# A change to a kernel

A Trainium2 kernel in Tile. Each change is traced through the code before it is run; then its result is given, and at the end why.

## The inputs

From the reference program:

~~~python
D_MODEL = 1024
BATCH = 1
SEQ = 256
DEPTH = 1
A_HEADS = 8
A_HEAD_DIM = 64
IDX_HEADS = 8
IDX_DIM = 64
TOPK_MAX = 256
B_HEADS = 8
Q_LORA = 384
KV_LORA = 256
QK_NOPE = 64
QK_ROPE = 32
V_DIM = 64
ROPE_THETA = 10000.0
Q_BLOCK = 128
N_EXPERTS = 32
TOP_K = 4
D_FF = 1024
SWIGLU_LIMIT = 7.0
SWIGLU_ALPHA = 1.702
DN_ALPHA = (2 * DEPTH) ** 0.25
DN_BETA = (8 * DEPTH) ** -0.25
LN_EPS = 1e-5
RMS_EPS = 1e-6
A_WIDTH = A_HEADS * A_HEAD_DIM
B_WIDTH = B_HEADS * V_DIM
SPLITS = (A_WIDTH, A_WIDTH, A_WIDTH, IDX_HEADS * IDX_DIM, IDX_DIM, IDX_HEADS,
          Q_LORA, KV_LORA, QK_ROPE, 2 * D_MODEL)
D_IN = sum(SPLITS)
kernel_name = "hybrid_dsa_mla_gated_moe_deepnorm"
_drawn_inputs = setup_inputs
def setup_inputs(seed: int = 0) -> dict:
    key = jax.random.key(seed)
    ks = jax.random.split(key, 24)
    f32 = jnp.float32
    L = DEPTH
    def nrm(k, shape, scale):
        return jax.random.normal(k, shape, f32) * scale
    x = nrm(ks[0], (BATCH, SEQ, D_MODEL), 1.0)
    start = jax.random.randint(ks[1], (BATCH, 1), 0, 4096, dtype=jnp.int32)
    positions = start + jnp.arange(SEQ, dtype=jnp.int32)[None, :]
    return {
        "x": x,
        "positions": positions,
        "w_in": nrm(ks[2], (L, D_MODEL, D_IN), D_MODEL ** -0.5),
        "b_gate": nrm(ks[3], (L, 2 * D_MODEL), 0.1),
        "rms_cq": 1.0 + nrm(ks[4], (L, Q_LORA), 0.01),
        "rms_ckv": 1.0 + nrm(ks[5], (L, KV_LORA), 0.01),
        "w_uq": nrm(ks[6], (L, Q_LORA, B_HEADS * (QK_NOPE + QK_ROPE)), Q_LORA ** -0.5),
        "w_ukv": nrm(ks[7], (L, KV_LORA, B_HEADS * (QK_NOPE + V_DIM)), KV_LORA ** -0.5),
        "w_o_a": nrm(ks[8], (L, A_WIDTH, D_MODEL), A_WIDTH ** -0.5),
        "w_o_b": nrm(ks[9], (L, B_WIDTH, D_MODEL), B_WIDTH ** -0.5),
        "w_out": nrm(ks[10], (L, D_MODEL, D_MODEL), D_MODEL ** -0.5 * DN_BETA),
        "ln1_g": 1.0 + nrm(ks[11], (L, D_MODEL), 0.01),
        "ln1_b": nrm(ks[12], (L, D_MODEL), 0.01),
        "w_router": nrm(ks[13], (L, D_MODEL, N_EXPERTS), D_MODEL ** -0.5),
        "b_router": nrm(ks[14], (L, N_EXPERTS), 0.01),
        "w_up": nrm(ks[15], (L, N_EXPERTS, D_MODEL, 2 * D_FF), D_MODEL ** -0.5),
        "b_up": nrm(ks[16], (L, N_EXPERTS, 2 * D_FF), 0.01),
        "w_down": nrm(ks[17], (L, N_EXPERTS, D_FF, D_MODEL), D_FF ** -0.5 * DN_BETA),
        "b_down": nrm(ks[18], (L, N_EXPERTS, D_MODEL), 0.01),
        "ln2_g": 1.0 + nrm(ks[19], (L, D_MODEL), 0.01),
        "ln2_b": nrm(ks[20], (L, D_MODEL), 0.01),
    }
def setup_inputs(seed=0):
    import zlib
    import numpy as np
    out = dict(_drawn_inputs(seed))
    spreads = {}
    factors = {'b_gate': 4.568,
     'rms_cq': 8.0,
     'rms_ckv': 8.0,
     'ln1_b': 2.691,
     'b_router': 3.155,
     'b_up': 8.0,
     'b_down': 8.0,
     'ln2_g': 5.675,
     'ln2_b': 5.898}
    for name, (base, spread) in spreads.items():
        noise = np.random.default_rng([zlib.crc32(name.encode()), seed]).standard_normal(out[name].shape)
        drawn = base * np.exp(spread * noise) if base else spread * noise
        out[name] = __import__('jax').numpy.asarray(drawn.astype(out[name].dtype))
    for name, factor in factors.items():
        out[name] = (out[name] * factor).astype(out[name].dtype)
    return out
~~~

## The kernel

This version passes the check below. Parts that the changes do not touch are left out, as marked.

~~~python
import math
from contextlib import ExitStack, nullcontext
import concourse.bass as bass
import concourse.tile as tile
from concourse import mybir
from concourse.bass import ds
from concourse.masks import make_identity
from concourse._compat import with_exitstack
F32 = mybir.dt.float32
F32R = mybir.dt.float32r
BF16 = mybir.dt.bfloat16
EN = mybir.EngineType
I32 = mybir.dt.int32
AF = mybir.ActivationFunctionType
OP = mybir.AluOpType
AX = mybir.AxisListType
PSUM = bass.MemoryType.PSUM
P = 128
D = 1024
T = 256
NT = T // P
KD = D // P
AH, AD = 8, 64
NSEL = 64
BH, QL, KVL, NOPE, ROPE, VD = 8, 384, 256, 64, 32, 64
NE, TOPK, FF = 32, 4, 1024
# ... lines 27 to 33 left out
NEG = -3.0e38
BIG = 1.0e30
# ... lines 36 to 50 left out
def decoder_layer(ctx: ExitStack, tc: tile.TileContext, A, dbg=None):
    nc = tc.nc
    te, ve, se, ge, sy = nc.tensor, nc.vector, nc.scalar, nc.gpsimd, nc.sync
    cst = ctx.enter_context(tc.tile_pool(name="cst", bufs=1))
    ring1 = ctx.enter_context(tc.tile_pool(name="ring1", bufs=NR1))
    ps4 = ctx.enter_context(tc.tile_pool(name="ps4", bufs=2, space=PSUM))
    ps2 = ctx.enter_context(tc.tile_pool(name="ps2", bufs=2, space=PSUM))
    ps1 = ctx.enter_context(tc.tile_pool(name="ps1", bufs=2, space=PSUM))
    def pair():
        return ps4.tile([P, 2, 512], F32, name="pair")
    def bank():
        return ps2.tile([P, 512], F32, name="bank")
    def misc():
        return ps1.tile([P, 512], F32, name="misc")
    turn, seq, once = [0], [ring1], []
    def slot(dtype=F32):
        if once:
            return once.pop()
        turn[0] += 1
        pool = seq[(turn[0] - 1) % len(seq)]
        return pool.tile([P, 2048], dtype, name="w", tag="x" if pool.name == "ringx" else "w")
    def rings(*pools):
        turn[0] = 0
        seq[:] = [p for p, n in pools for _ in range(n)]
    def dump(name, ap):
        if dbg is not None and name in dbg:
            sy.dma_start(dbg[name], ap)
    pre = tc.alloc_tile_pool(name="pre", bufs=1)
    src = tc.alloc_tile_pool(name="src", bufs=1)
    work = tc.alloc_tile_pool(name="work", bufs=2)
    att = tc.alloc_tile_pool(name="att", bufs=1)
    soon = tc.alloc_tile_pool(name="soon", bufs=1)
    xt = slot().rearrange("p (k t) -> p k t", k=KD)
    w0 = slot()
# ... lines 85 to 98 left out
    def load(i, k, n=2048):
        if i == 0:
            t = w0
        else:
            t = slot()
            sy.dma_start(t[:, :n], A["w_pre"][i][:, :n])
        return t[:, :n].rearrange("p (k c) -> p k c", k=k)
    xh = src.tile([P, KD, T], F32R, name="xh")
    xl = src.tile([P, KD, T], F32R, name="xl")
    flip, spare, aside = [0], [], [int(i) for i in POOL.split()]
    def part(w, a, k, to=None):
        if spare:
            hi, lo = spare[flip[0] % len(spare) if to is None else to]
# ... lines 112 to 116 left out
        se.copy(hi, w[:, a])
        (ge if flip[0] in aside else ve).tensor_sub(lo, w[:, a], hi.bitcast(F32))
        return [t.rearrange("p (k c) -> p k c", k=k) for t in (hi, lo)]
    def split(src, hi, lo):
        se.copy(hi, src)
        ve.tensor_sub(lo, src, hi.bitcast(F32))
    def mm3(out, lhs, rhs, start, stop):
        te.matmul(out, lhs[0], rhs[0], start=start, stop=False)
        te.matmul(out, lhs[0], rhs[1], start=False, stop=False)
        te.matmul(out, lhs[1], rhs[0], start=False, stop=stop)
    def mm8(out, lhs, rhs, n=KD):
        for k in range(n):
            te.matmul(out, lhs(k), rhs(k), start=(k == 0), stop=(k == n - 1))
    ident = cst.tile([P, P], F32, name="ident")
    make_identity(nc, ident)
    ones = cst.tile([P, P], F32, name="ones")
    ve.memset(ones, 1.0)
    tri = cst.tile([P, 2, P], BF16, name="tri")
    ve.memset(tri[:, 1], 1.0)
    ge.affine_select(out=tri[:, 0], in_=tri[:, 1], pattern=[[1, P]], compare_op=OP.is_gt, fill=0.0,
# ... lines 137 to 143 left out
    se.activation(warm, mhalf[:, 0:1], AF.Sin)
# ... lines 145 to 148 left out
    idle = misc()
    for _ in range(20):
        te.matmul(idle[:, :P], ones, ones, start=True, stop=True)
    vecT = cst.tile([P, 21], F32, name="vecT")
    pv = misc()
    te.transpose(pv[:, :21], vecs, ident[:21, :21])
    ve.tensor_copy(vecT, pv[:, :21])
    def xproj(out, w):
        for k in range(KD):
            mm3(out, (w[0][:, k], w[1][:, k]), (xh[:, k], xl[:, k]), k == 0, k == KD - 1)
# ... lines 159 to 174 left out
    def scores(b, S, q, k):
        big = pair().rearrange("p a (r t) -> p r a t", t=T)
        for r in range(4):
            te.matmul(big[:, r // 2, r % 2, :S], q(r)[:, b * P:(b + 1) * P], k(r)[:, :S], start=True, stop=True)
# ... lines 179 to 195 left out
    held = {}
    def half_proj(i, a):
        if a == 0:
            held[i] = bank().rearrange("p (a t) -> p a t", a=2), load(i, 2)
        ps, w = held[i]
        xproj(ps[:, a], part(w, a, KD))
        return ps
    def keys_first():
        for a in range(2):
            ps = half_proj(0, a)
        se.copy(kr_in, ps[:, 1:2])
        held["ki"] = ps
    def rotary_tables():
# ... lines 209 to 211 left out
        ve.tensor_scalar(ang[:, 0], pos, cc[:, 0:1], None, op0=OP.mult)
        ve.tensor_scalar(ang[:, 1], pos, cc[:, 1:2], None, op0=OP.mult)
        rn = tmp2[:, 0:2]
        ve.tensor_scalar(rn, ang, 1.0 / (2 * math.pi), MAGIC, op0=OP.mult, op1=OP.add)
        ve.tensor_scalar(rn, rn, MAGIC, None, op0=OP.subtract)
        for c in (C1, C2, C3):
            ve.scalar_tensor_tensor(ang, rn, -c, ang, op0=OP.mult, op1=OP.add)
        rc = tmp2[:, 2:4]
        ve.tensor_scalar(rn, ang, HALF_PI, -2 * math.pi, op0=OP.is_gt, op1=OP.mult)
        ve.scalar_tensor_tensor(rc, ang, HALF_PI, rn, op0=OP.add, op1=OP.add)
        for i, (src, j) in enumerate(((rc, 0), (ang, 0), (rc, 1), (ang, 1))):
            d = tr_[:, i] if i < 2 else trb[:, i - 2, 0]
            ve.tensor_scalar(d, src[:, j], PI_IN, -PI_IN, op0=OP.min, op1=OP.max)
            se.activation(d, d, AF.Sin)
            if i % 2:
                ve.tensor_scalar(d, d, cc[:, 2:3], None, op0=OP.mult)
    def indexer_key():
        rope(held["ki"][:, 0:1], 1, tab_a(1), [(kim, (slice(0, P), slice(0, 1)))])
    def rope_key():
# ... lines 231 to 233 left out
        for c in range(2):
            hs = slice(64 - 64 * c, 96 - 64 * c)
            se.copy(kbv[hs, :, c], kr[hs, None, :].to_broadcast([32, 4, T]))
        wiT = work.tile([64, T], F32, name="wiT", tag="sq")
        ve.tensor_scalar(wiT[32:40], kr_in[32:40, 0], 8 ** -0.5, None, op0=OP.mult)
        pt = misc()
        for b in range(NT):
            te.transpose(pt[:, 8 * b:8 * b + 8], wiT[32:40, b * P:(b + 1) * P], ident[32:40, 32:40])
# ... lines 242 to 246 left out
    def causal():
        for b in range(NT):
            ge.memset(cbias[b], 0.0)
            ge.affine_select(out=cbias[b], in_=cbias[b], pattern=[[-1, (b + 1) * P]], compare_op=OP.is_ge,
                             fill=-BIG, base=b * P, channel_multiplier=1)
# ... lines 252 to 260 left out
    def index_scores(b, g):
        S = (b + 1) * P
# ... lines 263 to 265 left out
        bg = scores(b, S, lambda r: qi[rows_of(r), r // 2], lambda r: kim[rows_of(r), 0])
        rel = work.tile([P, 4, T], F32, name="rel", tag="pr", bufs=4)
        se.activation(rel[:, :, :S].rearrange("p (r a) t -> p r a t", a=2), bg[:, :, :, :S], AF.Relu,
                      scale=AD ** -0.5)
        for r in range(4):
            hd = 4 * g + r
            if hd == 0:
                ve.tensor_scalar(sc[:, :S], rel[:, r, :S], wi[:, b, 0:1], None, op0=OP.mult)
            else:
                ve.scalar_tensor_tensor(sc[:, :S], rel[:, r, :S], wi[:, b, hd:hd + 1], sc[:, :S],
                                        op0=OP.mult, op1=OP.add)
    def selection(b):
        S = (b + 1) * P
        sc = held["sc", b]
        ge.affine_select(out=sc[:, :S], in_=sc[:, :S], pattern=[[-1, S]], compare_op=OP.is_ge,
                         fill=NEG, base=b * P, channel_multiplier=1)
        for _ in range(NSEL // 8):
            m8 = work.tile([P, 8], F32, name="m8")
            ve.max(out=m8, in_=sc[:, :S])
            ve.match_replace(out=sc[:, :S], in_to_replace=m8, in_values=sc[:, :S], imm_value=NEG)
        ve.tensor_scalar(mbias[b], sc[:, :S], -2.9e38, -BIG, op0=OP.is_gt, op1=OP.mult)
        ge.affine_select(out=mbias[b], in_=mbias[b], pattern=[[-1, S]], compare_op=OP.is_ge,
                         fill=-BIG, base=b * P, channel_multiplier=1)
    def square(i):
        for b in range(NT):
            j = 0 if i < 3 else 1
            te.matmul(held["ss"][:, 2 * b + j:2 * b + j + 1], held["sq", i][:, b * P:(b + 1) * P], ones[:, 0:1],
                      start=(i == 0 and b == 0), stop=(i == 4 and b == 1))
    def latent(i):
        if i == 0:
            held["ss"] = misc()
        if i % 2 == 0:
            held["lat"] = load(3 + i // 2, 2) if i < 4 else load(5, 1, 1024)
        ps = bank()
        xproj(ps[:, :T], part(held["lat"], i % 2, KD))
        sq = held["sq", i] = work.tile([P, T], F32, name="sq")
        se.activation(sq, ps[:, :T], AF.Square)
        g = vecT[:, 16 + i:17 + i]
        se.activation(ch[:, i], ps[:, :T], AF.Copy, scale=g)
        ve.scalar_tensor_tensor(cl[:, i], ps[:, :T], g, ch[:, i].bitcast(F32), op0=OP.mult, op1=OP.subtract)
        if i:
            square(i - 1)
    def latent_norms():
        square(4)
        ssv = held["ss"][:, :4].rearrange("p (b j) -> p b j", b=NT)
        for j, n in enumerate((QL, KVL)):
            ve.tensor_scalar(rs[:, :, j], ssv[:, :, j], 1.0 / n, RMS_EPS, op0=OP.mult, op1=OP.add)
        rsf = rs.rearrange("p b j -> p (b j)")
        rsqrt(rsf, rsf)
        ve.tensor_scalar(qsc[:, :, 0], rs[:, :, 0], (NOPE + ROPE) ** -0.5, None, op0=OP.mult)
        ve.tensor_scalar(qsc[:, :, 1], rs[:, :, 0], -((NOPE + ROPE) ** -0.5), None, op0=OP.mult)
        dg = held["dg"] = soon.tile([P, NT, P], F32, name="dg")
        for b in range(NT):
            ve.tensor_scalar(dg[:, b], ident, rs[:, b, 1:2], None, op0=OP.mult)
    def key_norms():
        pk = misc()
        te.matmul(pk[:, :T], ones, held["dg"].rearrange("p b t -> p (b t)"), start=True, stop=True)
        se.copy(rsk, pk[:, :T])
    def query_b(g, i):
# ... lines 325 to 327 left out
        ps = bank().rearrange("p (a t) -> p a t", a=2)
# ... lines 329 to 333 left out
    def key_b(g):
# ... lines 335 to 337 left out
        ps = bank().rearrange("p (a t) -> p a t", a=2)
# ... lines 339 to 346 left out
    def value_b(b):
        if b == 0:
            held["vb"] = att.tile([P, NT, 512], F32, name="vb", tag="v", bufs=2)
        ps = bank()
# ... lines 351 to 353 left out
        se.activation(held["vb"][:, b, :], ps, AF.Copy, scale=rs[:, b, 1:2])
    def values_a():
        held["va"] = va = att.tile([P, NT, 512], F32, name="va", tag="v", bufs=2)
        pv = [bank() for _ in range(NT)]
        for i in range(2):
            wv = load(13 + i, 2)
            for j in range(2):
                w = part(wv, j, 2)
                for b in range(NT):
                    for k2 in range(2):
                        k = 4 * i + 2 * j + k2
                        sl = slice(b * P, (b + 1) * P)
                        mm3(pv[b], (xh[:, k, sl], xl[:, k, sl]), (w[0][:, k2], w[1][:, k2]), k == 0, k == KD - 1)
        for b in range(NT):
            se.copy(va[:, b], pv[b])
    def softmax(name, b, q, k, bias, scale):
        S = (b + 1) * P
        bg = scores(b, S, q, k)
        pr = held[name] = work.tile([P, 4, T], F32, name="pr", bufs=4)
        st = work.tile([P, 4, 4], F32, name="st")
        for r in range(4):
            ve.tensor_tensor_reduce(out=pr[:, r, :S], in0=bg[:, r // 2, r % 2, :S], in1=bias[b], scale=1.0,
                                    scalar=-3.0e38, op0=OP.add, op1=OP.max, accum_out=st[:, 0, r:r + 1])
        pos_sc, neg_sc = scale
        ve.tensor_scalar(st[:, 1], st[:, 0], neg_sc, None, op0=OP.mult)
        for r in range(4):
            se.activation(pr[:, r, :S], pr[:, r, :S], AF.Exp, bias=st[:, 1, r:r + 1], scale=pos_sc,
# ... lines 381 to 387 stand in the diff
                (AD ** -0.5, -(AD ** -0.5)))
    def softmax_b(g, b):
        softmax(("b", g, b), b, lambda r: held["qb", 2 * g + r // 2][:, r % 2], lambda r: kbm[:, 4 * g + r], cbias,
                (qsc[:, b, 0:1], qsc[:, b, 1:2]))
    def turned(br, g, b):
        if g == b == 0:
            held["to", br] = [att.tile([P, 10, T], F32, name="pT0", tag="p0")[:, :8], att.tile([P, 8, P], F32, name="pT1", tag="p1"),
                              pre.tile([P, 4, T], F32R, name=br + "h"), pre.tile([P, 4, T], F32R, name=br + "l")]
        p0, p1 = held["to", br][:2]
        for c in range(b + 1):
            pt = misc().rearrange("p (r t) -> p r t", r=4)
            for r in range(4):
                te.transpose(pt[:, r, :], held[br, g, b][:, r, c * P:(c + 1) * P], ident)
            dst = p0[:, 4 * g:4 * g + 4, b * P:(b + 1) * P] if c == 0 else p1[:, 4 * g:4 * g + 4, :]
            (se.copy if c else ve.tensor_copy)(dst, pt)
    def mixed(br, j):
        p0, p1, oh, ol = held["to", br]
        v = held["v" + br]
        po = bank()
# ... lines 407 to 412 left out
    def gates(j, a):
        if a == 0:
            held["g", j] = bank().rearrange("p (a t) -> p a t", a=2), pre.tile([P, 2, T], F32, name="gT", bufs=KD), load(16 + j + j // 2, 2)
        ps, gT, w = held["g", j]
        xproj(ps[:, a], part(w, a, KD))
        se.activation(gT[:, a], ps[:, a], AF.Sigmoid, bias=vecT[:, 8 * a + j:8 * a + j + 1])
# ... lines 419 to 450 left out
    per = ctx.enter_context(tc.tile_pool(name="per", bufs=1, reuse_waits="tile", side="right"))
    moe = ctx.enter_context(tc.tile_pool(name="moe", bufs=1, reuse_waits="tile", side="right"))
    ring2 = ctx.enter_context(tc.tile_pool(name="ring2", bufs=NR2, reuse_waits="tile", side="right"))
    ringx = ctx.enter_context(tc.tile_pool(name="ringx", bufs=NRX, reuse_waits="tile", side="right"))
# ... lines 455 to 457 left out
    spare.append(pieces(per.tile([P, 2, 1024], F32R, name="sh", tag="h")))
    lnv = per.tile([96, P], F32, name="lnv")
    for n in range(3):
        sy.dma_start(lnv[32 * n:32 * n + 32], A["norms"])
    br = per.tile([NE, 1], F32, name="br")
    sy.dma_start(br, A["b_router"].rearrange("(a b) -> a b", b=1))
    brd = per.tile([NE, NE], F32, name="brd")
    ve.tensor_scalar(brd, ident[:NE, :NE], br, None, op0=OP.mult)
    wr = per.tile([P, KD, NE], F32, name="wr")
    sy.dma_start(wr, A["w_router"].rearrange("(k p) e -> p k e", p=P))
    def bias_parts(name, g, out):
        rows = A["b_" + name].rearrange("e (c n) -> (e c) n", n=512)
        raw = per.tile([96, 512], F32, name="braw")
        for i in range(3):
            sy.dma_start(raw[32 * i:32 * i + 32], rows[32 * g:32 * g + 32])
        if name == "up":
            ge.tensor_scalar(raw, raw, cc[:96, 3:4], None, op0=OP.add)
        three_parts(raw, out)
    def three_parts(raw, out):
        ge.tensor_copy(out, raw)
        ge.tensor_sub(raw, raw, out)
        for i in (1, 2):
            ge.tensor_copy(out[32 * i:32 * i + 32], raw[32 * i:32 * i + 32])
        ge.tensor_sub(raw[64:], raw[64:], out[64:])
        ge.tensor_copy(out[64:], raw[64:])
    bup = {}
    bdn = per.tile([96, 2, 512], BF16, name="bdown")
    def next_bup(g):
        bup[g] = per.tile([96, 512], BF16, name="bup", bufs=2)
        bias_parts("up", g, bup[g])
    lnp = per.tile([96, P], BF16, name="lnp")
# ... lines 489 to 494 stand in the diff
        pt = misc()
        te.transpose(pt[:, :32], lnv[:32], ident[:32, :32])
        lnT = per.tile([P, 32], F32, name="lnT")
        ve.tensor_copy(lnT, pt[:, :32])
        ge.tensor_scalar(lnv, lnv, cc[:96, 4:5], None, op0=OP.mult)
        three_parts(lnv, lnp)
        wg = per.tile([P, KD, NE], F32, name="wg")
        ge.tensor_mul(wg, wr, lnT[:, 0:8, None].to_broadcast([P, KD, NE]))
        ge.tensor_mul(wr, wr, lnT[:, 8:16, None].to_broadcast([P, KD, NE]))
        part_sums = per.tile([P, 2, NE], F32, name="part_sums")
        for i, t in enumerate((wg, wr)):
            ve.reduce_sum(out=part_sums[:, i], in_=t.rearrange("p k e -> p e k"), axis=AX.X)
        pt = misc()
        te.matmul(pt[:, :NE], ones, part_sums[:, 0], start=True, stop=True)
        te.matmul(pt[:, NE:2 * NE], ones[:NE, :], brd, start=True, stop=False)
        te.matmul(pt[:, NE:2 * NE], ones, part_sums[:, 1], start=False, stop=True)
        rt = per.tile([P, 2, NE], F32, name="rt")
        ve.tensor_scalar(rt[:, 0], pt[:, :NE], -1.0, None, op0=OP.mult)
        ve.tensor_copy(rt[:, 1], pt[:, NE:2 * NE])
        return wg, rt, lnT
    def half(c):
        return slice(512 * c, 512 * c + 512)
    uo = [pair() for _ in range(NT)]
    def w_out(j, b, w):
        bs = slice(b * P, (b + 1) * P)
        for c in range(2):
            mm3(uo[b][:, c], (mixed_h[j % 2][:, bs], mixed_l[j % 2][:, bs]), (w[0][:, 0, half(c)], w[1][:, 0, half(c)]),
                j == 0, j == KD - 1)
# ... lines 523 to 525 left out
    ring4 = ctx.enter_context(tc.tile_pool(name="ring4", bufs=NR4, reuse_waits="tile", side="right"))
    wg, rt, lnT = router_tables()
# ... lines 528 to 530 left out
    for j in range(KD):
        if j % 2 == 0:
            wo = load(15 + 3 * (j // 2), 2)
        ps = misc().rearrange("p (a t) -> p a t", a=2)
        w = part(wo, j % 2, KD)
# ... lines 536 to 548 left out
        if j == 3:
            xr = ringx.tile([P, NT, D], F32, name="xr", tag="x")
            for b in range(NT):
                sy.dma_start(xr[:, b, :], A["x"][b * P:(b + 1) * P, :])
        m = [moe.tile([P, T], F32R, name="m" + n, tag="pm" if n == "h" else "pgT", bufs=2) for n in "hl"]
# ... lines 554 to 561 left out
    ring3 = ctx.enter_context(tc.tile_pool(name="ring3", bufs=NR3, reuse_waits="tile"))
    def bn(src, b, c):
        if c == 0:
            stats[b] = moe.tile([P, 2, 6], F32, name="bs", bufs=2)
        ve.bn_stats(out=stats[b][:, c], in_=src)
    def moments(b):
        mv = moe.tile([P, 2], F32, name="mv", bufs=2)
        ve.bn_aggr(out=mv, in_=stats[b])
        rstd = moe.tile([P, 1], F32, name="rstd", bufs=2)
        ve.tensor_scalar(rstd, mv[:, 1:2], LN_EPS, None, op0=OP.add)
        rsqrt(rstd, rstd)
        return mv[:, 0:1], rstd
    def center(dst, src, c, mean, gb):
        ve.scalar_tensor_tensor(dst, src, mean, gb(0, c), op0=OP.subtract, op1=OP.mult)
    def scale(dst, c, rstd, gb):
        ve.scalar_tensor_tensor(dst, dst, rstd, gb(1, c), op0=OP.mult, op1=OP.add)
    def shift_of(mean, rstd):
        shift = moe.tile([P, 1], F32, name="shift", bufs=2)
        ge.tensor_mul(shift, mean, rstd)
        ge.tensor_scalar(shift, shift, -1.0, None, op0=OP.mult)
        return shift
    def scale_shift_aside(dst, c, gb):
        ge.tensor_mul(dst, dst, gb(0, c))
# ... lines 585 to 591 stand in the diff
    msk = per.tile([P, NT, NE], BF16, name="msk")
    gate = per.tile([P, NT, NE], F32, name="gate")
    def residual(ps, b, c):
        ve.scalar_tensor_tensor(h[:, b, half(c)], xr[:, b, half(c)], ALPHA, ps, op0=OP.mult, op1=OP.add)
    def transpose_u(b, c):
        pt = bank().rearrange("p (k t) -> p k t", k=4)
        for k in range(4):
# ... lines 599 to 606 stand in the diff
        m8 = per.tile([P, 8], F32, name="m8", bufs=2)
        ve.max(out=m8, in_=lg[:, b])
        rep = moe.tile([P, NE + 4], F32, name="rep", bufs=2)
        ve.match_replace(out=rep, in_to_replace=m8, in_values=lg[:, b], imm_value=NEG)
        ve.tensor_scalar(msk[:, b], rep[:, :NE], -2.9e38, None, op0=OP.is_lt)
        return m8
    def gates_of(b, m8):
        sm = moe.tile([P, 4], F32, name="sm", bufs=2)
        ve.tensor_scalar(sm[:, 0:1], m8[:, 4:5], -1.0, None, op0=OP.mult)
        se.activation(gate[:, b], lg[:, b, :NE], AF.Exp, bias=sm[:, 0:1])
        ve.tensor_tensor_reduce(out=gate[:, b], in0=gate[:, b], in1=msk[:, b], scale=1.0, scalar=0.0,
                                op0=OP.mult, op1=OP.add, accum_out=sm[:, 1:2])
        ve.reciprocal(sm[:, 2:3], sm[:, 1:2])
        ve.tensor_scalar(gate[:, b], gate[:, b], sm[:, 2:3], None, op0=OP.mult)
    def select(e0):
        pm = moe.tile([P, NT, 2, CAP], F32, name="pm", bufs=2)
        for b in range(NT):
# ... lines 624 to 626 left out
    def shift_scale(dst, src, k, act):
        if act:
            se.activation(dst, src, AF.Identity, bias=lnT[:, 8 + k:9 + k], scale=lnT[:, k:k + 1])
        else:
            ve.tensor_scalar(dst, src, lnT[:, k:k + 1], lnT[:, 8 + k:9 + k], op0=OP.mult, op1=OP.add)
    def gather(pm, kk, some=(0, 4)):
        pt = misc().rearrange("p (k s) -> p k s", k=4)
# ... lines 634 to 639 left out
    def gathered(pt, kk, act):
        xg = moe.tile([P, 4, P], F32, name="xg", bufs=2)
# ... lines 642 to 648 left out
    def bias_up(ea, up):
        for c in range(4):
            put_bias(up[c % 2][:, c // 2], bup[ea // 8], 4 * (ea % 8) + c, 4)
            yield
    slot1 = per.tile([P, NT, NE], F32, name="slot1")
    nblk_i = per.tile([P, NE + 1], I32, name="nblk_i")
    def count_blocks():
        pc = bank()[:, :NE]
        te.matmul(pc, tri[:, 1], msk[:, 0], start=True, stop=False)
        te.matmul(pc, tri[:, 1], msk[:, 1], start=False, stop=True)
        cnt = per.tile([P, NE], F32, name="cnt")
        ve.tensor_copy(cnt, pc)
        nblk = per.tile([P, NE + 1], F32, name="nblk")
        ve.tensor_scalar(nblk[:, :NE], cnt, 0.5, None, op0=OP.is_gt)
        for i in range(1, T // CAP):
            ve.scalar_tensor_tensor(nblk[:, :NE], cnt, CAP * i + 0.5, nblk[:, :NE], op0=OP.is_gt, op1=OP.add)
        ve.reduce_max(out=nblk[:, NE:NE + 1], in_=nblk[:, :NE], axis=AX.X)
        ve.tensor_copy(nblk_i, nblk)
    with tc.manual_schedule(engines={EN.PE, EN.DVE, EN.Activation}):
        hb = lambda b, c: h[:, b, half(c)]
        w_out(KD - 1, 0, w)
        for c in range(2):
            residual(uo[0][:, c], 0, c)
        w_out(KD - 1, 1, w)
        for c in range(2):
            transpose_u(0, c)
        for c in range(2):
            residual(uo[1][:, c], 1, c)
# ... lines 677 to 716 stand in the diff
    order = seq[turn[0] % len(seq):] + seq[:turn[0] % len(seq)]
    turn[0] = 0
    seq[:] = [ring4] * NR4 + order + [ringx] + [ring3] * NR3 + [ringx]
    def add_rows(b, c, ps):
        ve.tensor_add(acc[:, b, half(c)], acc[:, b, half(c)], ps)
    def sigmoid(up, c, y):
        se.activation(y[:, 1, half(c)], up[c][:, 0], AF.Sigmoid, scale=SW)
    def swiglu(up, c, y):
        li, sg = y[:, 0, half(c)], y[:, 1, half(c)]
        ve.tensor_scalar(li, up[c][:, 1], LIMIT + 1.0, 1.0 - LIMIT, op0=OP.min, op1=OP.max)
        ve.scalar_tensor_tensor(sg, up[c][:, 0], LIMIT, sg, op0=OP.min, op1=OP.mult)
        ve.scalar_tensor_tensor(li, sg, LIMIT / (1.0 + math.exp(-SW * LIMIT)), li, op0=OP.min, op1=OP.mult)
    def transpose_y(y, q, room):
        aT = y[:, 1].rearrange("p (j s) -> p j s", j=8)
        yv = y[:, 0].rearrange("s (a p i) -> s a i p", a=4, i=2)
        pt = room.rearrange("p (j s) -> p j s", j=4)
        for j in range(4):
            jj = 4 * q + j
            te.transpose(pt[:, j], yv[:, jj // 2, jj % 2, :], ident)
        se.copy(aT[:, 4 * q:4 * q + 4], pt)
        return aT
# ... lines 738 to 747 left out
    def last_norm(at):
        for i in range(4):
            se.copy(at[:, i], spread(2 + i // 2, i % 2, misc()))
        return at
    def scaled_residual():
        for c in range(2):
            g = spread(0, c, misc())
            for b in range(NT):
                ve.scalar_tensor_tensor(acc[:, b, half(c)], h[:, b, half(c)], ALPHA, g, op0=OP.mult, op1=OP.mult)
# ... lines 757 to 762 left out
    ahead = [(fetch_up, i, k) for k in range(KD) for i in range(2)][:-2]
    ahead += [(fetch_down, i, a) for a in range(4) for i in range(2)][:NR1 + NR2 + NR3 + NR4 + NRX - len(ahead)]
    early = {(f, e, k): f(e, k, slot()) for f, e, k in ahead}
    early[fetch_up, 0, KD - 1] = fetch_up(0, KD - 1, acc.rearrange("p b d -> p (b d)"))
    early[fetch_up, 1, KD - 1] = fetch_up(1, KD - 1, moe.tile([P, 2048], F32, name="wy", tag="y"))
    def fetch(f, e, k):
        return early.pop((f, e, k)) if (f, e, k) in early else f(e, k, slot())
    def parts(y, dn, gs, c):
        se.activation(y[:, 0, half(c)], dn[c], AF.Copy, scale=gs)
        ve.scalar_tensor_tensor(y[:, 1, half(c)], dn[c], gs, y[:, 0, half(c)].bitcast(F32),
                                op0=OP.mult, op1=OP.subtract)
    def parts_of(dn, gs):
        y = moe.tile([P, 2, FF], F32R, name="yp", tag="y")
        for c in range(2):
            parts(y, dn, gs, c)
        return y
    def scatter(out, b, c, pT, y, start, stop=True):
        for a in range(2):
            te.matmul(out, pT[:, b, :], y[:, a, half(c)], start=(start and a == 0), stop=(stop and a == 1))
    def slots_of(ea, pm):
        pT = moe.tile([P, NT, P], F32R, name="pgT", bufs=2)
        gs = moe.tile([P, 1], F32, name="gsl", bufs=2)
        pt = bank()
        for b in range(NT):
            te.transpose(pt[:, P * b:P * b + P], pm[:, b].rearrange("p e s -> p (e s)"), ident)
        for b in range(NT):
            te.matmul(pt[:, 2 * P:2 * P + 2], pm[:, b].rearrange("p e s -> p (e s)"), gate[:, b, ea:ea + 2],
                      start=(b == 0), stop=(b == NT - 1))
        se.copy(pT, pt[:, :2 * P].rearrange("p (b t) -> p b t", b=NT))
        for i in range(2):
            ve.tensor_copy(gs[64 * i:64 * i + 64], pt[64 * i:64 * i + 64, 2 * P + i:2 * P + i + 1])
        return pT, gs
    def add_scattered(ea, b, pT, y):
        for c in range(2):
            pa = misc()
            if ea == 0:
                spread(1, c, pa, last=False)
            scatter(pa, b, c, pT, y, ea > 0)
            add_rows(b, c, pa)
    order = tc.manual_schedule(engines={EN.PE, EN.DVE, EN.Activation})
    with order:
        pm, up, xg = pm0, up0, [xg0, None]
        before = None
        def up_products(up, ws, k):
            for c in range(4):
                for i in range(2):
                    te.matmul(up[c % 2][64 * i:64 * i + 64, c // 2], xg[k // 4][:, k % 4, 64 * i:64 * i + 64],
                              ws[i][:, 512 * c:512 * c + 512], start=False, stop=(k == KD - 1))
        def down_products(dn, aT, ws, a, cs=(0, 1), js=(0, 1)):
            for c in cs:
                for j in js:
                    for i in range(2):
                        te.matmul(dn[c][64 * i:64 * i + 64, :], aT[:, 2 * a + j, 64 * i:64 * i + 64],
                                  ws[i][:, D * j + 512 * c:D * j + 512 * c + 512], start=False, stop=(a == 3 and j == 1))
        def bias_down(ea, dn, c):
            put_bias(dn[c], bdn[:, ea // 16], 2 * (ea % 16) + c, 2)
        for ea in range(0, NE - 4, 2):
            for k in range(KD):
                if ea == 0 and k == 2:
                    xg[1] = gathered(gather(pm, 1), 1, lambda k4: k4 % 2 == 0)
                up_products(up, [fetch(fetch_up, ea + i, k) for i in range(2)], k)
                if ea == 0 and k == 4:
                    count_blocks()
                if k in (1, 2) and before:
                    add_scattered(ea - 2, k - 1, *before)
                if k == 3:
                    next_pm = select(ea + 2)
                if k == 4:
                    pT, gs = slots_of(ea, pm)
            if ea % 8 == 2 and ea < NE - 8:
                next_bup(ea // 8 + 1)
            y = moe.tile([P, 2, FF], F32, name="y")
# ... lines 835 to 837 left out
            next_a = gather(next_pm, 0)
            dn = [bank(), bank()]
            aT = transpose_y(y, 0, misc())
            xg = [gathered(next_a, 0, lambda k4: True), None]
            swiglu(up, 1, y)
            for c in range(2):
                bias_down(ea, dn, c)
            for a in range(4):
                down_products(dn, aT, [fetch(fetch_down, ea + i, a) for i in range(2)], a)
                if a == 0:
                    transpose_y(y, 1, misc())
                    xg[1] = gathered(gather(next_pm, 1), 1, lambda k4: False)
                    if ea == 0:
                        scaled_residual()
            y = parts_of(dn, gs)
            before = pT, y
            pm, up = next_pm, [pair(), pair()]
# ... lines 855 to 860 stand in the diff
            wdn[e, 3] = slot()
        for c, js in ((0, slice(0, 2)), (1, slice(0, 1)), (1, slice(1, 2))):
# ... lines 863 to 869 stand in the diff
        downs = lambda p, a: [wdn[p + i, a] for i in range(2)]
        for k in range(KD):
            up_products(up, ups(ea, k), k)
            if k in (1, 2):
                add_scattered(ea - 2, k - 1, *before)
            if k == 3:
# ... lines 876 to 881 stand in the diff
        swiglu(up, 0, y)
        next_a = gather(next_pm, 0)
        aT = transpose_y(y, 0, misc())
        xg = [gathered(next_a, 0, lambda k4: True), None]
        swiglu(up, 1, y)
        next_a = gather(next_pm, 1)
        up = [pair(), pair()]
# ... lines 889 to 900 stand in the diff
        dn = [bank(), bank()]
# ... lines 902 to 941 stand in the diff
        dst = lambda b, c: rows[:, b, half(c)]
        bn(src(0, 1), 0, 1)
        st = [moments(0)]
        bn(src(1, 1), 1, 1)
        shift = shift_of(*st[0])
        se.activation(dst(0, 1), src(0, 1), AF.Identity, bias=shift, scale=st[0][1])
        scale_shift_aside(dst(0, 1), 1, gb)
        st.append(moments(1))
        center(dst(0, 0), src(0, 0), 0, st[0][0], gb)
        scale(dst(0, 0), 0, st[0][1], gb)
        for c in range(2):
            center(dst(1, c), src(1, c), c, st[1][0], gb)
            scale(dst(1, c), c, st[1][1], gb)
# ... lines 955 to 964 stand in the diff
        ve.tensor_copy(sl, slot1[:, :, ds(e, 1)].rearrange("p b o -> p (b o)"))
        ve.tensor_copy(gt, gate[:, :, ds(e, 1)].rearrange("p b o -> p (b o)"))
        bu = slot()[0:1, :]
        sy.dma_start(bu, A["b_up"][ds(e, 1), :])
        bd = slot()[0:1, :D]
        sy.dma_start(bd, A["b_down"][ds(e, 1), :])
        ve.tensor_scalar(sl, sl, float(base), None, op0=OP.subtract)
        ve.tensor_scalar(bu[:, D:], bu[:, D:], 1.0, None, op0=OP.add)
        pm, pg = [moe.tile([P, NT, P], F32, name=n, tag="pm", bufs=2) for n in ("pm", "pg")]
        for b in range(NT):
            ve.tensor_scalar(pm[:, b], iota1, sl[:, b:b + 1], None, op0=OP.is_equal)
            ve.tensor_scalar(pg[:, b], pm[:, b], gt[:, b:b + 1], None, op0=OP.mult)
        xgs = []
        for kk in range(KD // 4):
            xg = moe.tile([P, 4, P], F32, name="xg", bufs=2)
            xgs.append(xg)
            pt = misc().rearrange("p (k s) -> p k s", k=4)
# ... lines 982 to 987 left out
        pt = misc().rearrange("p (b t) -> p b t", b=4)
        for b in range(NT):
            te.transpose(pt[:, b], pg[:, b], ident)
        pgT = moe.tile([P, NT, P], F32, name="pgT", bufs=2)
        se.copy(pgT, pt[:, :NT])
        up = [pair(), pair()]
        for c in range(4):
            te.matmul(up[c % 2][:, c // 2], ones[0:1, :], bu[:, 512 * c:512 * c + 512], start=True, stop=False)
        for k in range(KD):
            t = slot()
            sy.dma_start(t, w_up_rows[ds(e * KD + k, 1)].rearrange("a p f -> p (a f)"))
            for c in range(4):
                te.matmul(up[c % 2][:, c // 2], xgs[k // 4][:, k % 4], t[:, 512 * c:512 * c + 512], start=False, stop=(k == KD - 1))
        y = moe.tile([P, 2, FF], F32, name="y")
# ... lines 1002 to 1004 left out
        for q in range(2):
            aT = transpose_y(y, q, misc())
        dn = [bank(), bank()]
        for c in range(2):
            te.matmul(dn[c], ones[0:1, :], bd[:, 512 * c:512 * c + 512], start=True, stop=False)
        for a in range(4):
            t = slot()
            sy.dma_start(t, w_dn_rows[ds(e * 4 + a, 1)].rearrange("a p f -> p (a f)"))
            for j in range(2):
                for c in range(2):
                    te.matmul(dn[c], aT[:, 2 * a + j], t[:, D * j + 512 * c:D * j + 512 * c + 512],
                              start=False, stop=(a == 3 and j == 1))
        for c in range(2):
            se.copy(y[:, 0, 512 * c:512 * c + 512], dn[c])
        for b in range(NT):
            for c in range(2):
                pa = misc()
                te.matmul(pa, pgT[:, b, :], y[:, 0, 512 * c:512 * c + 512], start=True, stop=True)
# ... lines 1023 to 1033 left out
    with tc.If(most > 1):
        at = slot().rearrange("p (v n) -> p v n", v=4)
        for b in range(NT):
            bn(acc[:, b, half(0)], b, 0)
        final(lambda b, c: acc[:, b, half(c)], last_norm(at))
_INS = ["x", "positions", "b_gate", "rms_cq", "rms_ckv", "ln1_g", "ln1_b", "w_router", "b_router",
        "w_up", "b_up", "w_down", "b_down", "ln2_g", "ln2_b"]
def _pack(inputs):
# ... lines 1042 to 1053 left out
    mixed = [c for a in range(2) for half in range(2) for c in r(32 * half + 16 * a, 16)]
    def two(base, c):
        return wi[:, :, [base + 64 * h + d for h in (2 * c, 2 * c + 1) for d in mixed]]
    def pair(base, g):
        return flat(two(base, 2 * g), two(base, 2 * g + 1))
    w8 = np.zeros((P, KD, P), wi.dtype)
# ... lines 1060 to 1063 left out
    blocks += [pair(OQI, g) for g in range(2)]
# ... lines 1065 to 1072 left out
    blocks.append(flat(ukv[:, :, [c for h in range(8) for c in r(128 * h, 64)]
                           + [c for h in range(8) for c in r(128 * h + 64, 64)]]))
    for g in range(2):
        blocks += [pair(OQA, g), pair(OKA, g)]
    blocks += [flat(wi[:, 4 * i:4 * i + 4, OVA:OVA + 512]) for i in range(2)]
    for m in range(4):
        blocks.append(flat(*(w[:, :, P * j:P * j + P] for j in (2 * m, 2 * m + 1) for w in (oa, ob))))
# ... lines 1080 to 1083 left out
def _layout(inputs):
# ... lines 1085 to 1091 left out
    arrays["xT"] = np.ascontiguousarray(arrays["x"].T.reshape(KD, P, T).transpose(1, 0, 2))
# ... lines 1093 to 1114 left out
~~~

## The check

Each version is built for the chip and then run in the instruction-level simulator with its race detector on. The run must end, and the outputs must be finite and agree with the reference within bounds. A version can fail by a data race, a semaphore race, a deadlock, NaN or inf, wrong values, a read of memory that it has not written, or a refusal by the build. The simulator fills memory that was never written with NaN and refuses most reads of bytes that still belong to an earlier tile. Tile gives a tile its slot at its first write; tiles of one tag take their slots in the order in which the code first writes them, while other ready work may be reordered; a deadlock over slots is found when the kernel is built. The race detector takes semaphore waits and drains, with what follows from them, as order. Queue order serves between TensorE's matmuls and transposes, except in the row-tile case below; on another engine it does not order a compute instruction's write after an earlier compute instruction's read, whatever the distance. It also counts as data races, when nothing orders them, two engines on one PSUM bank and 32-partition quadrant, reads included; two matmuls from different row tiles of one tiling mode into one bank and quadrant; and two Pool instructions in which different Q7 cores both read or both write the same 16 partitions, the cores being counted from each operand's start partition. A wait on an engine's compute instruction covers its earlier compute instructions. Most reads of SBUF or PSUM bytes last written under another tensor's name are refused, padding included.

## Change 1, to the kernel above

~~~diff
--- before.py
+++ after.py
@@ -381,7 +381,7 @@
                           accum_out=st[:, 2, r:r + 1])
         ve.reciprocal(st[:, 3], st[:, 2])
         for r in range(4):
-            ve.tensor_scalar(pr[:, r, :S], pr[:, r, :S], st[:, 3, r:r + 1], None, op0=OP.mult)
+            se.activation(pr[:, r, :S], pr[:, r, :S], AF.Copy, scale=st[:, 3, r:r + 1])
     def softmax_a(g, b):
         softmax(("a", g, b), b, lambda r: held["qa", g][rows_of(r), r // 2],
                 lambda r: kam[rows_of(r), 2 * g + r // 2], mbias,
@@ -489,6 +489,9 @@
     pick = per.tile([96, 32], BF16, name="pick")
     for i in range(3):
         ve.tensor_copy(pick[32 * i:32 * i + 32], ident[32 * i:32 * i + 32, 32 * i:32 * i + 32])
+    fold = per.tile([P, NE], F32, name="fold")
+    for i in range(4):
+        ve.tensor_copy(fold[32 * i:32 * i + 32], ident[32 * i:32 * i + 32, 32 * i:32 * i + 32])
     spare.append(pieces(moe.tile([P, 2, 1024], F32R, name="sy", tag="y")))
     spare.append(pieces(per.tile([P, 2, 1024], F32R, name="sacc", tag="acc")))
     def router_tables():
@@ -585,7 +588,8 @@
         ge.tensor_add(dst, dst, gb(1, c))
     stats = [None] * NT
     h = per.tile([P, NT, D], F32, name="h")
-    lgp = [misc()[:, :NE] for _ in range(NT)]
+    lgb = [misc() for _ in range(NT)]
+    lgp = [t[:, T:T + NE] for t in lgb]
     uT = moe.tile([P, KD, T], F32, name="uT", tag="y")
     lg = per.tile([P, NT, NE + 4], F32, name="lg")
     ve.memset(lg[:, :, NE:], 3.0e38)
@@ -599,8 +603,13 @@
             te.transpose(pt[:, k, :], h[:, b, (4 * c + k) * P:(4 * c + k + 1) * P], ident)
         se.copy(uT[:, 4 * c:4 * c + 4, b * P:(b + 1) * P], pt)
     def logits(b, c):
-        for k in range(4 * c, 4 * c + 4):
-            te.matmul(lgp[b], uT[:, k, b * P:(b + 1) * P], wg[:, k, :], start=(k == 0), stop=(k == KD - 1))
+        for i in range(4):
+            te.matmul(lgb[b][32 * i:32 * i + 32, :P], wg[:, 4 * c + i, :], uT[:, 4 * c + i, b * P:(b + 1) * P],
+                      start=(c == 0), stop=(c == 1))
+    def sum_logits(b):
+        s4 = moe.tile([P, P], F32, name="s4", tag="pgT", bufs=2)
+        se.copy(s4, lgb[b][:, :P])
+        te.matmul(lgp[b], s4, fold, start=True, stop=True)
     def choose(b, mean, rstd):
         ve.scalar_tensor_tensor(lg[:, b, :NE], rt[:, 0], mean, lgp[b], op0=OP.mult, op1=OP.add)
         ve.scalar_tensor_tensor(lg[:, b, :NE], lg[:, b, :NE], rstd, rt[:, 1], op0=OP.mult, op1=OP.add)
@@ -677,40 +686,51 @@
         for c in range(2):
             bn(hb(0, c), 0, c)
         st = [moments(0)]
-        logits(0, 0)
+        for c in range(2):
+            logits(0, c)
         for c in range(2):
             transpose_u(1, c)
         for c in range(2):
             bn(hb(1, c), 1, c)
         st.append(moments(1))
-        logits(0, 1)
+        sum_logits(0)
         for c in range(2):
             logits(1, c)
-        top = [choose(0, *st[0])]
-        shift = shift_of(*st[0])
-        for c in range(2):
-            se.activation(hb(0, c), hb(0, c), AF.Identity, bias=shift, scale=st[0][1])
-            ve.tensor_scalar(hb(1, c), hb(1, c), st[1][0], st[1][1], op0=OP.subtract, op1=OP.mult)
-        top.append(choose(1, *st[1]))
+        shift = [shift_of(*m) for m in st]
+        keep = bank()
+        def idle_work(n):
+            for _ in range(n):
+                te.matmul(keep, tri[:96, 1], bup[0], start=True, stop=True)
+        def normalise(b, c):
+            se.activation(hb(b, c), hb(b, c), AF.Identity, bias=shift[b], scale=st[b][1])
         up0 = [pair(), pair()]
+        fill = bias_up(0, up0)
+        next(fill)
+        next(fill)
+        sum_logits(1)
+        idle_work(4)
+        top = [choose(b, *st[b]) for b in range(NT)]
+        normalise(0, 0)
+        normalise(1, 0)
         pr = bank()
         te.matmul(pr[:, 0:NE], tri[:, 0], msk[:, 0], start=True, stop=True)
         te.matmul(pr[:, NE:2 * NE], tri[:, 1], msk[:, 0], start=True, stop=False)
-        for _ in bias_up(0, up0):
+        for _ in fill:
             pass
+        idle_work(2)
         te.matmul(pr[:, NE:2 * NE], tri[:, 0], msk[:, 1], start=False, stop=True)
-        keep = bank()
-        for _ in range(5):
-            te.matmul(keep[:, :P], ones, ones, start=True, stop=True)
+        idle_work(4)
         ve.scalar_tensor_tensor(slot1, pr[:, :2 * NE].rearrange("p (b e) -> p b e", b=NT), 1.0, msk,
                                 op0=OP.add, op1=OP.mult)
         pm0 = select(0)
-        for b in range(NT):
-            gates_of(b, top[b])
         xg0 = moe.tile([P, 4, P], F32, name="xg", bufs=2)
         firsts = [gather(pm0, 0, (2 * i, 2 * i + 2)) for i in range(2)]
         for k4 in range(4):
             shift_scale(xg0[:, k4], firsts[k4 // 2][:, k4], k4, k4 % 2 == 0)
+        for b in range(NT):
+            normalise(b, 1)
+        for b in range(NT):
+            gates_of(b, top[b])
     dump("gate", gate)
     dump("slot1", slot1)
     acc = per.tile([P, NT, D], F32, name="acc")
@@ -855,6 +875,7 @@
             for _ in bias_up(ea + 2, up):
                 pass
         ea, eb = NE - 4, NE - 2
+        gb2 = slot().rearrange("p (v n) -> p v n", v=4)
         wup = {(e, k): fetch_up(e, k, slot()) for p in (ea, eb) for k in range(KD) for e in (p, p + 1)}
         wdn = {(e, a): fetch_down(e, a, slot()) for p in (ea, eb) for a in range(4) for e in (p, p + 1) if (p, a) != (eb, 3)}
         for e in (eb, eb + 1):
@@ -863,7 +884,6 @@
             for e in (eb, eb + 1):
                 sy.dma_start(wdn[e, 3].rearrange("p (j f) -> p j f", j=2)[:, js, half(c)],
                              down_view(e)[:, 3, :].rearrange("p (j f) -> p j f", j=2)[:, js, half(c)])
-        gb2 = slot().rearrange("p (v n) -> p v n", v=4)
         yb = slot().rearrange("p (a n) -> p a n", a=2)
         yp = slot(F32R).rearrange("p (a n) -> p a n", a=2)
         ups = lambda p, k: [wup[p + i, k] for i in range(2)]
@@ -876,6 +896,8 @@
                 next_pm = select(eb)
             if k == 4:
                 slots_a = slots_of(ea, pm)
+            if k == 5:
+                last_norm(gb2)
         y = moe.tile([P, 2, FF], F32, name="y")
         for c in range(2):
             sigmoid(up, c, y)
@@ -889,12 +911,18 @@
         for _ in bias_up(eb, up):
             pass
         xg[1] = gathered(next_a, 1, lambda k4: False)
+        def bring(c):
+            for b in range(NT):
+                te.matmul(halves[c][b], ident, acc[:, b, half(c)], start=True, stop=False)
         for k in range(KD):
             up_products(up, ups(eb, k), k)
             if k == 0:
                 transpose_y(y, 1, misc())
             if k == 4:
                 slots_b = slots_of(eb, next_pm)
+            if k == 5:
+                halves = [[misc() for _ in range(NT)]]
+                bring(0)
         for c in range(2):
             sigmoid(up, c, yb)
             swiglu(up, c, yb)
@@ -902,40 +930,36 @@
         for c in range(2):
             bias_down(ea, dn, c)
         down_products(dn, aT, downs(ea, 0), 0)
-        last_norm(gb2)
+        room = pair()
+        aTb = transpose_y(yb, 0, room[:, 0])
         down_products(dn, aT, downs(ea, 1), 1)
-        aTb = transpose_y(yb, 0, misc())
-        transpose_y(yb, 1, misc())
-        down_products(dn, aT, downs(ea, 2), 2)
-        both = pair()
-        total = [[misc(), misc()], [both[:, c] for c in range(2)]]
-        for b in range(NT):
-            for c in range(2):
-                te.matmul(total[b][c], ident, acc[:, b, half(c)], start=True, stop=False)
-        down_products(dn, aT, downs(ea, 3), 3)
+        transpose_y(yb, 1, room[:, 1])
+        for a in (2, 3):
+            down_products(dn, aT, downs(ea, a), a)
         y = parts_of(dn, slots_a[1])
-        both = pair()
-        dn = [both[:, c] for c in range(2)]
+        dn = [pair()[:, 0], room[:, 0]]
         for c in range(2):
             bias_down(eb, dn, c)
+        pT, gs = slots_b
         for a in range(3):
             down_products(dn, aTb, downs(eb, a), a)
             if a == 0:
-                for b in range(NT):
-                    for c in range(2):
-                        scatter(total[b][c], b, c, slots_a[0], y, False, False)
-        pT, gs = slots_b
+                halves.append([bank() for _ in range(NT)])
+                bring(1)
+                for c in range(2):
+                    for b in range(NT):
+                        scatter(halves[c][b], b, c, slots_a[0], y, False, False)
         down_products(dn, aTb, downs(eb, 3), 3, (0,))
         parts(yp, dn, gs, 0)
         for j in range(2):
             down_products(dn, aTb, downs(eb, 3), 3, (1,), (j,))
         for b in range(NT):
-            scatter(total[b][0], b, 0, pT, yp, False)
-        bn(total[0][0], 0, 0)
+            scatter(halves[0][b], b, 0, pT, yp, False)
+        bn(halves[0][0], 0, 0)
         parts(yp, dn, gs, 1)
-        bn(total[1][0], 1, 0)
-        for b in range(NT):
-            scatter(total[b][1], b, 1, pT, yp, False)
+        bn(halves[0][1], 1, 0)
+        for b in range(NT):
+            scatter(halves[1][b], b, 1, pT, yp, False)
     def final(src, at):
         gb = lambda i, c: at[:, 2 * i + c]
         rows = slot().rearrange("p (b d) -> p b d", b=NT)
@@ -955,10 +979,10 @@
         for b, c in ((0, 0), (1, 0), (0, 1), (1, 1)):
             sy.dma_start(A["out"][b * P:(b + 1) * P, half(c)], dst(b, c))
     with tc.manual_schedule(engines={EN.PE, EN.DVE, EN.Activation}):
-        final(lambda b, c: total[b][c], gb2)
+        final(lambda b, c: halves[c][b], gb2)
         for b in range(NT):
             for c in range(2):
-                se.copy(acc[:, b, half(c)], total[b][c])
+                se.copy(acc[:, b, half(c)], halves[c][b])
     def more(e, base):
         sl = moe.tile([P, NT], F32, name="sl")
         gt = moe.tile([P, NT], F32, name="gt")
~~~

### Trace

1. Hunks in order.
- softmax: the final scaling of `pr` moves from VectorE to ScalarE (Copy with a pointer scale `st[:, 3, r]`).
- New `fold` [128,32] f32 in `per`, four stacked 32×32 identities.
- `lgb` holds two whole `misc` banks; `lgp` is now columns 256:288 of them.
- `logits` writes four column tiles [32,128] of `lgb[b]`; `sum_logits` copies them to `s4` (tag pgT, bufs 2) and multiplies by `fold`.
- The routing block is reordered; `keep` (tag bank) moves up; `normalise` is split by half; `bias_up(0)` is split.
- `gb2` takes its ring slot earlier; `last_norm` moves to k == 5 of ea.
- `halves[0]` = two misc tiles at k == 5 of eb; `room` = pair; `dn` = new pair bank 0 and `room[:, 0]`; `halves[1]` = two bank tiles.
- `final` and the `acc` copies read `halves`.

2. Softmax and fold. ScalarE Copy with a pointer scale, SBUF in place, fp32; the scale is written by `ve.reciprocal` on the preceding line and Tile tracks it. `fold` blocks start at partitions 0, 32, 64, 96, with input and output on the same quadrant; all 128×32 elements are written.

3. New logits. lhsT `wg[:, 4c+i, :]` is [128,32], rhs is [128,128], the output has 32 partitions at 32i. For c = 0 each matmul has start=True. Does i = 1 clear the bits of i = 0? The Trainium skill, "PSUM — Partial Sum Buffer", gives the zero region as bank × written quadrants, so the four groups are independent. For c = 1 each adds chunk 4+i. These are column tiles of one row tile, which may share a bank. `s4[32i+e, t]` times `fold` gives out[t, e] = sum over i, hence all 8 chunks. Its start=True clears bits only, after `se.copy` has read columns 0:128, and it writes columns 256:288. Both transposes of block b precede `logits(b, ·)`. The pgT tag has two slots for two `s4` tiles; the earlier `ml` tiles are last read by `w_out(KD-1, 1)`, which stands before in the PE order.

4. PSUM slots in the routing block. Tag bank, two slots: transpose tiles of (0,0), (0,1), (1,0), (1,1), then `keep`, then `pr`. `keep` is first written in `idle_work(4)`, after the copies of earlier tiles were issued; `pr` takes the other slot. `keep` is [128,512] from `tri[:96,1]` [96,128] and `bup[0]` [96,512], both bf16. Tag pair: `up0` replaces `uo`, whose last readers `residual(uo[1]…)` come earlier on VectorE. Tag misc: `lgb` are last read in `choose`, before the gathers allocate. No cycle appears.

5. Order of `normalise`. `choose` uses raw logits with mean and rstd, unaffected. `normalise(b, 0)` overwrites `h` after `transpose_u` and `bn` have read it. `gather(pm0, 0, …)` needs chunks 0–3, columns 0:512, which is half 0 and is normalised for both b. The body of `gather` is left out. `gather(pm, 1)` runs at ea = 0, k = 2, after `normalise(b, 1)`. `gates_of` still precedes `slots_of` at k = 4.

6. `gb2` earlier. Its slot is first written at k = 5 of ea, by ScalarE. The slot's previous tenant is a weight of the main loop, read by PE before this point. The number of ring tiles is the same, but the long-lived one moves: which later tile cycles back onto its slot? NR1–NR4 and NRX are left out, so that count cannot be formed. 16+16+16+2+... tiles follow up to the first `rows`: 32 `wup`, 14 + 2 `wdn`, `yb`, `yp`, `rows`, 51 in all. Pools have several slots each, so one held slot leaves the others rotating; a cycle needs a one-slot pool, which is not visible. The misc tiles of `last_norm` (four) are each copied out at once.

7. Misc tag at the tail. `halves[0]` takes both misc slots at k = 5 of eb and holds them until the `acc` copies. Does any `misc()` follow? `slots_of` uses `bank()`. `transpose_y(y, 1, misc())` is at k = 0, earlier. The later transposes use `room`. `bias_down` calls `put_bias`, left out, with its output passed in. `final` prints no `misc()`. `bring(0)` reads `acc` after both `add_scattered(ea-2, ·)`, which ran at k = 1, 2 of ea.

8. Pair tag at the tail. `up` of eb holds two slots. `room` is first written by `transpose_y(yb, 0, room[:, 0])`, after `sigmoid` and `swiglu` on `up[0]` are issued; one slot frees. `pair()[:, 0]` is first written in `bias_down(eb, dn, 0)`, and takes the slot of `up[1]`, also finished. `room[:, 0]` is reused as `dn[1]`: the transposes wrote it, `se.copy` read it into `aTb[:, 0:4]`, then `put_bias` writes the same tile, a tracked write after read. The start flag inside `put_bias` is left out; the following `start=False` products rely on it as for every other `dn`. `room[:, 1]` is a separate bank, copied out earlier.

9. Overwrite of `aTb`. `aT = yb[:, 1]` holds sigmoid values; both `swiglu(up, c, yb)` are done before either transpose, so nothing is lost. `aT` for ea lives in `y` of tag y. `parts_of` allocates `yp` with tag y after down products a = 0..3 have all been issued on PE, so the slot frees.

10. Bank tag at the tail. `dn` of ea holds both slots until `parts_of` reads them. `halves[1]` is first written in `bring(1)`, after `down_products(eb, 0)`; `parts_of` depends only on earlier PE work, so the slots free. `slots_b`'s bank was read at k = 4. PSUM total stays 4 + 2 + 2 banks.

11. Accumulation in `halves[c][b]`. Each tile has its own bank: start=True with `acc`, two scatters of ea with no start, two of eb with stop on the last. The index is [c][b] in `bring`, both scatters, `bn(halves[0][0], 0, 0)`, `bn(halves[0][1], 1, 0)`, `final` and the copies. `pT` tiles of `slots_a` and `slots_b` fill the two pgT slots. Engines on one bank are serialised by the tracker within each tile; `dn[0]` and `dn[1]` now lie in different tiles.

12. Space. `fold` adds 128 bytes per partition; `s4` is 512 bytes within a tag of 1024. `shift` has bufs 2 and both are live until `normalise(b, 1)`.

13. Weighing. No fault follows from the printed lines. The riskiest new access is the write into `room[:, 0]` as `dn[1]`, closed by `se.copy(aT[:, 4*q:4*q+4], pt)` reading the same tile earlier. The open risk is a slot deadlock from the earlier `gb2`, resting on unseen ring sizes; second, a build objection to reopening `room`. The version is expected to pass.

Verdict before the run: it passes the check (chance of passing: 70 in 100).

### Result

The version deadlocked.

~~~text
DeadlockException: Deadlock detected!
Tile w_6249 (needed by I-6250, InstDMACopy from kernel.py::781) is waiting for a slot of tag 'w' (without tag= or offset=, a tile's tag is its name) of pool 'ring3' (bufs=4); all of that tag's slots are held by w_6209, w_6211, w_6213, w_6215.
Tile w_6247 (needed by I-6248, InstDMACopy from kernel.py::781) is waiting for a slot of tag 'x' of pool 'ringx' (bufs=2); all of that tag's slots are held by w_6207, w_6217.
Tile w_6259 (needed by I-6260, InstDMACopy from kernel.py::781) is waiting for a slot of tag 'w' (without tag= or offset=, a tile's tag is its name) of pool 'ring4' (bufs=2); all of that tag's slots are held by w_6219, w_6221.
Tile w_6243 (needed by I-6244, InstDMACopy from kernel.py::781) is waiting for a slot of tag 'w' (without tag= or offset=, a tile's tag is its name) of pool 'ring2' (bufs=5); all of that tag's slots are held by w_6203, w_6205, w_6223, w_6225, w_6227.
Tile misc_6360 (needed by I-6361, InstMatmult from kernel.py::765) is waiting for a slot of tag 'misc' (without tag= or offset=, a tile's tag is its name) of pool 'ps1' (bufs=2); all of that tag's slots are held by misc_6348, misc_6354.
Tile w_6233 (needed by I-6234, InstDMACopy from kernel.py::781) is waiting for a slot of tag 'w' (without tag= or offset=, a tile's tag is its name) of pool 'ring1' (bufs=7); all of that tag's slots are held by w_6193, w_6195, w_6197, w_6199, w_6201, w_6229, w_6231.
If the tiles on a line above must be live at the same time, raise bufs= for their tag or give some of them another tag.
  line 1135, in kernel: with tile.TileContext(nc, schedule_with_timeline_sim=True) as tc:
~~~

## Trying a fix

`misc_6360` waits in a matmul at line 765, likely inside `spread`; the holders `misc_6348` and `misc_6354` fit the first two tiles of `last_norm(gb2)` at `k == 5`. Their copies write `gb2`, whose own first write is the first of them. All `wup` and `wdn` loads precede that write in code, so `gb2` queues behind its pool's waiting load, whichever ring it has. Those loads (`w_6233` to `w_6259`) need slots that only later products on PE release, and PE stands at `misc_6360`. Allocating `gb2` first reserved nothing; `last_norm` moved to `k == 5` closed the cycle. A repair must write `gb2` before those loads in code. Returning `last_norm` to the down products would meet `halves[0]` holding both misc slots.

~~~diff
--- before.py
+++ after.py
@@ -877,4 +877,5 @@
         ea, eb = NE - 4, NE - 2
         gb2 = slot().rearrange("p (v n) -> p v n", v=4)
+        last_norm(gb2)
         wup = {(e, k): fetch_up(e, k, slot()) for p in (ea, eb) for k in range(KD) for e in (p, p + 1)}
         wdn = {(e, a): fetch_down(e, a, slot()) for p in (ea, eb) for a in range(4) for e in (p, p + 1) if (p, a) != (eb, 3)}
@@ -897,6 +898,4 @@
             if k == 4:
                 slots_a = slots_of(ea, pm)
-            if k == 5:
-                last_norm(gb2)
         y = moe.tile([P, 2, FF], F32, name="y")
         for c in range(2):
~~~

`gb2` now waits only for main-loop weights, whose products precede it on PE, so its copies run and the misc tiles rotate. It then keeps one ring slot to the end. The message's smallest pools have two slots, so at least one still rotates, and weights are consumed in allocation order. `yb` and `yp` are first written after all `wup` tiles are used. Remaining risks are a later hidden fault in the tail's PSUM tiles or the rewritten routing, and tile space. Chance of passing: 77 in 100.

The patched version passed the check.

The run confirms that writing `gb2` ahead of the loads cures the deadlock; the patched version was not run on a chip. The cause's "A repair must write `gb2` before those loads in code" is too strong: it suffices that the unread loads ahead of it in its own pool leave it a slot, as they did before the change. Given up are the place at `k == 5` and one ring slot held longer. The place of `misc_6360` inside `spread` is inferred from left-out lines.

## Why change 1 failed

The deciding rule is the check's: tiles of one tag are first written in the order in which the code writes them, and a slot is given at that first write.

What protected these lines before the change was the place of `last_norm(gb2)`: it followed 34 reads by PE, the 32 `wup` tiles and two of `wdn`. That left 14 unread tiles for the 20 ring slots, so no load ahead of `gb2` had to wait.

On a chip. The build stops while the instructions are being ordered, so no program exists and nothing reaches a chip.

The trace in hindsight. Step 6 went wrong: "The slot's previous tenant is a weight of the main loop, read by PE before this point" and "a cycle needs a one-slot pool". Both assume that `gb2` is served in `slot()` call order, although its first write stands after the loads of 48 tiles in the code. The single ring sizes were not needed. At `k == 5` of `ea`, PE has read 12 tiles, and 36 tiles of 8 KiB are unread: 288 KiB against a 224 KiB partition, so the rotation of `seq` had to fill the pool of `gb2` ahead of it. "Each copied out at once" is therefore false: the third `misc()` waits on a copy that has no destination. The total of 51 up to the first `rows` is right. Step 1's "`gb2` takes its ring slot earlier" is the same slip. Step 13 named this risk and ranked it below a pass; its "No fault follows from the printed lines" is false by the count above. Its second risk, reopening `room`, stands in the patched version too, which passed.

To carry over. When the first write of a tile that shares a tag with prefetched loads moves earlier in a manually ordered schedule, count the loads of that tag written before it in the code and still unread at the new point, and compare that number with the slots; moving the `tile()` call does not move it up the queue.
